# A change to a kernel

A Trainium2 kernel in Tile. Each change is traced through the code before it is run; then its result is given, and at the end why.

## The inputs

From the reference program:

~~~python
D_MODEL = 1024
BATCH = 1
SEQ = 256
DEPTH = 1
SSD_EXPAND = 2
SSD_D_INNER = SSD_EXPAND * D_MODEL
SSD_HEAD_DIM = 64
SSD_N_HEADS = SSD_D_INNER // SSD_HEAD_DIM
SSD_N_GROUPS = 4
SSD_HEADS_PER_GROUP = SSD_N_HEADS // SSD_N_GROUPS
SSD_D_STATE = 128
SSD_CONV_WIDTH = 4
SSD_CONV_DIM = SSD_D_INNER + 2 * SSD_N_GROUPS * SSD_D_STATE
DT_MIN = 0.001
DT_MAX = 0.1
A_MIN = 1.0
A_MAX = 16.0
RET_N_HEADS = 8
RET_QK_HEAD_DIM = D_MODEL // RET_N_HEADS
RET_V_HEAD_DIM = 2 * RET_QK_HEAD_DIM
RET_QK_DIM = RET_N_HEADS * RET_QK_HEAD_DIM
RET_V_DIM = RET_N_HEADS * RET_V_HEAD_DIM
ROPE_BASE = 10000.0
MAX_POS_OFFSET = 4096
CHUNK = 128
FFN_DIM = 2816
FFN_RESIDUAL_WEIGHT = 0.5
N_MOD = 9
EPS = 1e-6
MIX_IN_SIZES = (SSD_D_INNER, SSD_CONV_DIM, SSD_N_HEADS, RET_QK_DIM, RET_QK_DIM,
                RET_V_DIM, RET_V_DIM, D_MODEL, D_MODEL)
MIX_IN_DIM = sum(MIX_IN_SIZES)
kernel_name = "hybrid_ssd_retention_macaron_adaln"
~~~

The reference program's inputs, by name, type and shape:

~~~text
x: float32 [1, 256, 1024]
c: float32 [1, 1024]
positions: int32 [1, 256]
ada_w: float32 [1, 1024, 9216]
ada_b: float32 [1, 9216]
norm_ffn1_w: float32 [1, 1024]
ffn1_w_in: float32 [1, 1024, 5632]
ffn1_w_out: float32 [1, 2816, 1024]
norm_mix_w: float32 [1, 1024]
mix_w_in: float32 [1, 1024, 13344]
mix_gate_b: float32 [1, 2048]
ssd_conv_w: float32 [1, 4, 3072]
ssd_conv_b: float32 [1, 3072]
ssd_dt_bias: float32 [1, 32]
ssd_a_log: float32 [1, 32]
ssd_d: float32 [1, 32]
ssd_norm_w: float32 [1, 2048]
ret_norm_w: float32 [1, 2048]
w_br_ssd: float32 [1, 2048, 1024]
w_br_ret: float32 [1, 2048, 1024]
mix_w_out: float32 [1, 1024, 1024]
norm_ffn2_w: float32 [1, 1024]
ffn2_w_in: float32 [1, 1024, 5632]
ffn2_w_out: float32 [1, 2816, 1024]
norm_final_w: float32 [1024]
~~~

## The kernel

This version passes the check below. Parts that the changes do not touch are left out, as marked.

~~~python
import math
from contextlib import ExitStack
import numpy as np
import concourse.bacc as bacc
import concourse.bass as bass
import concourse.tile as tile
from concourse import mybir
from concourse._compat import with_exitstack
from concourse.bass_utils import run_bass_kernel_spmd
F32 = mybir.dt.float32
F32R = mybir.dt.float32r
I32 = mybir.dt.int32
AF = mybir.ActivationFunctionType
ALU = mybir.AluOpType
P = 128
T = 256
D = 1024
KD = D // P
FFN = 2816
NF = FFN // P
DI = 2048
NH = 32
EPS = 1e-6
N_MOD = 9
C_Z, C_XS, C_B, C_C, C_DT = 0, 2048, 4096, 4608, 5120
C_Q, C_K, C_V, C_G, C_GS, C_GR = 5152, 6176, 7200, 9248, 11296, 12320
MIX_IN = 13344
V_N1, V_N2, V_N3, V_AB = 0, 8, 16, 24
V_CW, V_CB = 96, 192
V_GB, V_SN, V_RN = 216, 232, 248
V_DS, V_DTB, V_AL = 264, 280, 312
N_VEC = 344
U_ROW = 320
HALVES_AT = {"still": (6, 1056), "alike": (48, 1072)}
K_TRI, K_M = 0, 128
K_INV, K_SGN = 256, 257
N_CONST = 258
H_ID, H_N1, H_AB = KD * T, KD * T + P, KD * T + P + KD
N_HEAD = H_AB + 2 * KD
STAGE_BUFS = 4
HALF_BUFS = 4
SLOTS = 17
WIDE_BUFS = 5
F1 = 8
ORDER = (
# ... lines 46 to 55 left out
def constants():
    c = np.zeros((P, N_CONST), np.float32)
    i = np.arange(P)
    c[:, K_TRI:K_TRI + P] = i[:, None] <= i[None, :]
    c[:, K_M:K_M + P] = 1.0 / D
    c[:, K_INV] = 10000.0 ** (-(i % 64) / 64.0)
    c[:, K_SGN] = np.where(i < 64, -1.0, 1.0)
    lg = np.log1p(-np.exp2(-5.0 - np.arange(8)))
    rel = np.arange(T)[None, :] - i[:, None]
    dm = np.where(rel >= 0, np.exp(lg[:, None, None] * np.maximum(rel, 0)), 0.0) * P ** -0.5
    dm = np.ascontiguousarray(dm.transpose(1, 0, 2).reshape(P, 8 * T)).astype(np.float32)
    return c, dm
@with_exitstack
def layer(ctx: ExitStack, tc: tile.TileContext, a, out, packing):
    nc = tc.nc
    pe, act, dve = nc.tensor, nc.scalar, nc.vector
    cst = ctx.enter_context(tc.tile_pool(name="cst", bufs=1))
    wp = ctx.enter_context(tc.tile_pool(name="wp", bufs=1))
    sp = ctx.enter_context(tc.tile_pool(name="sp", bufs=1))
    dp = ctx.enter_context(tc.tile_pool(name="dp", bufs=1, space=bass.MemoryType.DRAM))
    pp = ctx.enter_context(tc.tile_pool(name="pp", bufs=4, space=bass.MemoryType.PSUM))
    pm = ctx.enter_context(tc.tile_pool(name="pm", bufs=4, space=bass.MemoryType.PSUM))
    for tag, n, bufs in (("am", KD, 2), ("g", KD, 2), ("eb", 4, 1), ("gap", 8, 1)):
        sp.tile([P, n], F32, tag=tag, name=tag, bufs=bufs)
    uid = [0]
    def nm(s):
        uid[0] += 1
        return f"{s}_{uid[0]}"
    def proj_ps():
        return pp.tile([P, 2, T], F32, tag="proj", name=nm("proj"))
    def misc_ps():
        return pm.tile([P, 512], F32, tag="misc", name=nm("misc"))
    def stage():
        return wp.tile([P, 2048], F32, tag="wst", name=nm("wst"), bufs=STAGE_BUFS)
    used = {}
    def fetch(st, w, lay):
        n, at_ = st.shape[1], used.get(w, 0)
        used[w] = at_ + P * n
        packing.append((w, at_, n, lay))
        nc.sync.dma_start(st, a[w][at_:at_ + P * n].rearrange("(p n) -> p n", p=P))
    def load(w, r0, nk, c0, ncol):
        st = stage()[:, :nk * ncol]
        fetch(st, w, lambda m: m[r0:r0 + nk * P, c0:c0 + ncol].reshape(nk, P, ncol)
              .transpose(1, 0, 2))
        return st.rearrange("p (k n) -> p k n", k=nk)
    def weight_halves(kind="still"):
        t = wp.tile([P, 2048 + 64], F32R, tag="wh", name=nm("wh"), bufs=HALF_BUFS)
        return tuple(t[:, at_:at_ + 1024] for at_ in HALVES_AT[kind])
    def half(v, kind="still"):
        nk, n = v.shape[1], v.shape[2]
        hi, lo = weight_halves(kind)
        hi = hi[:, :nk * n].rearrange("p (k n) -> p k n", k=nk)
        lo = lo[:, :nk * n].rearrange("p (k n) -> p k n", k=nk)
        act.copy(hi, v)
        dve.tensor_tensor(lo, v, hi.bitcast(F32), ALU.subtract)
        return hi, lo
    def split_into(hi, lo, src):
        cast = act.copy(hi, src).ins
        return cast, dve.tensor_tensor(lo, src, hi.bitcast(F32), ALU.subtract).ins
    def mm3(o, l, r, first, last, skip=False, turned=False):
        if turned:
            pe.matmul(o, l[1], r[0], start=False, stop=False, skip_group_check=skip)
            pe.matmul(o, l[0], r[0], start=False, stop=False, skip_group_check=skip)
            pe.matmul(o, l[0], r[1], start=False, stop=False, skip_group_check=skip)
            return
        pe.matmul(o, l[0], r[0], start=first, stop=False, skip_group_check=skip)
        pe.matmul(o, l[0], r[1], start=False, stop=False, skip_group_check=skip)
        pe.matmul(o, l[1], r[0], start=False, stop=last, skip_group_check=skip)
    def at(pair, *idx):
        return pair[0][idx], pair[1][idx]
    def wide_at(u, kt):
        return u[2][:, kt, :], u[3][:, kt, :]
    al = slice(None)
    k = cst.tile([P, N_CONST], F32, name="k")
    head = cst.tile([P, N_HEAD], F32, name="head")
    h = head[:, :KD * T].rearrange("p (f t) -> p f t", f=KD)
    ident = head[:, H_ID:H_ID + P]
    triu = k[:, K_TRI:K_TRI + P]
    mean_m = k[:, K_M:K_M + P]
    ones = cst.tile([P, P], F32, name="ones")
    dve.memset(ones, 1.0)
    epsc = cst.tile([P, 1], F32, name="epsc")
    dve.memset(epsc, EPS)
    phase = {"load": None, "uses": []}
    def table(name):
        ins = act.preload_act_table_set(name).ins
        for u_ in phase["uses"]:
            tc.add_manual_dep(ins, u_.name, mybir.DependencyInfo(
                mybir.DependencyClass.NoSync, mybir.DependencyReason.DATA), reason="table order")
        phase.update(load=ins, uses=[])
    def lookup(*args, **kw):
        with tc.issue_after(phase["load"]):
            phase["uses"].append(act.activation(*args, **kw).ins)
    col = cst.tile([P, N_VEC], F32, name="col")
    cb = cst.tile([P, D], F32, name="cb")
    raw = cst.tile([P, N_MOD, KD], F32, name="raw")
    modc = cst.tile([P, N_MOD, KD], F32, name="modc")
    rope_c = cst.tile([P, T], F32, name="ropec")
    rope_s = cst.tile([P, T], F32, name="ropes")
    def ada_dots(st, j, f0):
        for i in range(st.shape[1]):
            dve.scalar_tensor_tensor(st[:, i, :], st[:, i, :], 1.0, cb, ALU.mult, ALU.mult,
                                     accum_out=raw[:, j, f0 + i:f0 + i + 1])
    def ada_rows(st, j, f0):
        n = st.shape[1] // D
        fetch(st, "ada_w", lambda m: m[:, j * D + f0 * P:j * D + (f0 + n) * P].T
              .reshape(n, P, D).transpose(1, 0, 2))
        return st.rearrange("p (f k) -> p f k", f=n)
    ada_room = [stage]
    def ada_piece(j, k2):
        ada_dots(ada_rows(ada_room[0](), j, 2 * k2), j, 2 * k2)
        if k2 == KD // 2 - 1:
            dve.tensor_tensor(modc[:, j, :], raw[:, j, :],
                              col[:, V_AB + j * KD:V_AB + (j + 1) * KD], ALU.add)
    ada_todo = [(j, k2) for j in (2, 4, 3, 5, 7, 6, 8) for k2 in range(KD // 2)]
    def ada_next(*which):
        if ada_todo and (not which or ada_todo[0][0] in which):
            ada_piece(*ada_todo.pop(0))
    def rstd(parts, mean):
        ps = misc_ps()
        for i, s in enumerate(parts):
            pe.matmul(ps[:, :T], mean, s, start=i == 0, stop=i == len(parts) - 1)
        rs = sp.tile([P, T], F32, tag="rs", name=nm("rs"), bufs=2)
        t = sp.tile([P, T], F32, tag="rt", name=nm("rt"), bufs=2)
        lookup(rs, ps[:, :T], AF.Ln, bias=epsc)
        lookup(rs, rs, AF.Exp, scale=-0.5)
        dve.tensor_tensor(t, rs, rs, ALU.mult)
        dve.scalar_tensor_tensor(t, ps[:, :T], EPS, t, ALU.add, ALU.mult)
        dve.tensor_scalar(t, t, -0.5, 1.5, ALU.mult, ALU.add)
        dve.tensor_tensor(rs, rs, t, ALU.mult)
        return rs
    def new_u():
        full = [sp.tile([P, KD, U_ROW], F32R, tag=n, name=nm(n), bufs=1) for n in ("uh", "ul")]
        return tuple(t[:, :, :T] for t in full) + tuple(t[:, :, :T + 2] for t in full)
    def u_tile(u, f, t, jsh):
        sh = modc[:, jsh, f:f + 1]
        act.activation(u[0][:, f, :], t, AF.Identity, bias=sh)
        dve.scalar_tensor_tensor(u[1][:, f, :], t, sh, u[0][:, f, :].bitcast(F32),
                                 ALU.add, ALU.subtract)
    sums = []
    def square_add(f):
        if f == 0:
            sums[:] = [sp.tile([P, T], F32, tag="ssum", name=nm("ssum"), bufs=1)]
            act.activation(sums[0], h[:, f, :], AF.Square)
            return
        sq = sp.tile([P, T], F32, tag="sq", name=nm("sq"), bufs=2)
        act.activation(sq, h[:, f, :], AF.Square)
        if f < KD - 1:
            dve.tensor_tensor(sums[0], sums[0], sq, ALU.add)
        else:
            sums.append(sq)
    def scale_col(vn, jsc):
        am = sp.tile([P, KD], F32, tag="am", name=nm("am"), bufs=2)
        dve.scalar_tensor_tensor(am, modc[:, jsc, :], 1.0, col[:, vn:vn + KD], ALU.add, ALU.mult)
        return am
    ready = []
    def modulated(ha, u, jsh, w, cols, at_kt=1, c_next=None):
        rs = []
# ... lines 214 to 220 left out
            dve.tensor_tensor(t, t, rs, ALU.mult)
            u_tile(u, f, t, jsh)
        if c_next is not None:
            ready.append(half(st[:, :, P:]))
        b = sp.tile([P, 4], F32, tag="eb", name=nm("eb"), bufs=1)
        for i in range(4):
            dve.tensor_copy(b[:, i:i + 1], ps[i][:, T:T + 1])
            dve.tensor_tensor(ps[i][:, :T], ps[i][:, :T], rs, ALU.mult)
        return [(ps[i][:, :T], b[:, i:i + 1]) for i in range(4)]
    def early_project(w, cols, u, at_kt, between):
        sts = [load(w, 0, KD, c0, 256) for c0 in cols]
        ps = [proj_ps().rearrange("p f t -> p (f t)") for _ in range(2)]
        ps += [misc_ps() for _ in range(2)]
        for kh in range(2):
            hv = [half(st[:, 4 * kh:4 * kh + 4, :]) for st in sts]
            for kk in range(4):
                kt = 4 * kh + kk
                if kt == at_kt:
                    between()
                for i in range(2):
                    for f in range(2):
                        mm3(ps[2 * i + f][:, :T + 2], at(hv[i], al, kk, slice(f * P, (f + 1) * P)),
                            wide_at(u, kt), kt == 0, kt == KD - 1)
        return ps
    def pair_halves(w, c0):
        st = load(w, 0, KD, c0, 256)
        return [half(st[:, :, f * P:(f + 1) * P]) for f in range(2)]
    def pair_project(w, c0, u, ready=None):
        st = None if ready else load(w, 0, KD, c0, 256)
        ps = proj_ps()
        for f in range(2):
            hv = ready[f] if ready else half(st[:, :, f * P:(f + 1) * P])
            for kt in range(KD):
                mm3(ps[:, f, :], at(hv, al, kt), at(u, al, kt), kt == 0, kt == KD - 1,
                    turned=kt == 4)
        return ps
    def swiglu(fp, pg, pu, ah, alo, f0):
        n = pg.shape[1]
        s = fp.tile([P, 2, T], F32, tag="s", name=nm("s"), bufs=2)[:, :n, :]
        lookup(s, pg, AF.Silu)
        dve.tensor_tensor(s, s, pu, ALU.mult)
        return split_into(ah[:, f0:f0 + n, :], alo[:, f0:f0 + n, :], s)[1]
    def residual(jg, factor, am, ha, u, jsh):
        g = sp.tile([P, KD], F32, tag="g", name=nm("g"), bufs=2)
        dve.tensor_scalar(g, modc[:, jg, :], factor, None, ALU.mult)
        def shift():
            split_into(u[2][:, :, T:], u[3][:, :, T:],
                       modc[:, jsh, :].unsqueeze(2).broadcast_to([P, KD, 2]))
        def done(f, ps):
            if f == KD - 2:
                shift()
            dve.scalar_tensor_tensor(h[:, f, :], ps, g[:, f:f + 1], h[:, f, :], ALU.mult, ALU.add)
            square_add(f)
            act.activation(ha(f), h[:, f, :], AF.Copy, scale=am[:, f:f + 1])
            act.activation(u[0][:, f, :], h[:, f, :], AF.Copy, scale=am[:, f:f + 1])
            dve.tensor_tensor(u[1][:, f, :], ha(f), u[0][:, f, :].bitcast(F32), ALU.subtract)
        return done
    def contract(w, nk, acts, done, each=lambda: None):
        for f2 in range(KD // 2):
            ps = [proj_ps(), proj_ps()]
            for k0 in range(0, nk, 8):
                kn = min(8, nk - k0)
                st = load(w, k0 * P, kn, f2 * 256, 256)
                for f in range(2):
                    hv = half(st[:, :, f * P:(f + 1) * P])
                    for kt in range(kn):
                        mm3(ps[f][:, 0, :], at(hv, al, kt), acts(k0 + kt),
                            k0 + kt == 0, k0 + kt == nk - 1, turned=kt == 4)
                    if k0 + kn == nk:
                        done(f2 * 2 + f, ps[f][:, 0, :])
                each()
    w1 = "ffn1_w_in"
    with (tc.tile_pool(name="ep", bufs=1) as ep,
          tc.manual_schedule(engines={e.engine for e in (pe, act, dve, nc.sync)})):
        table("silu_and_others")
        crow = ep.tile([1, D], F32, name="crow")
        nc.sync.dma_start(crow, a["c"])
        for queue, c0, c1 in ((act, 0, 4 * T), (nc.sync, 4 * T, N_HEAD)):
            queue.dma_start(head[:, c0:c1], a["head"][:, c0:c1])
        def ada01(kt):
            st = ep.tile([P, 2 * D], F32, tag="ada", name=nm("ada"), bufs=4)
            return [ada_rows(st[:, i * D:(i + 1) * D], 1 - i, kt) for i in range(2)]
        def w01(kt):
            st = stage()
            parts = ((0,), (1,)) if kt == 0 else ((0, 1),)
            for js in parts:
                fetch(st[:, js[0] * F1 * P:(js[-1] + 1) * F1 * P], w1, lambda m, js=js: np.stack(
                    [m[kt * P:(kt + 1) * P, j * FFN:j * FFN + F1 * P] for j in js], axis=1))
            return st.rearrange("p (j n) -> p j n", j=2)
        def warm(n):
            ps = misc_ps()
            for i in range(n):
                pe.matmul(ps[:, :P], ones, ones, start=True, stop=True)
        sts, wst = [], []
        for kt in range(3):
            sts.append(ada01(kt))
            wst.append(w01(kt))
        mean1 = ep.tile([P, P], F32, name="mean1")
        dve.memset(mean1, 1.0 / D)
        bn1 = ep.tile([P, KD], F32, name="bn1")
        cps, stat = [misc_ps() for _ in range(2)], misc_ps()
        for q in range(2):
            pe.matmul(cps[q], ones[0:1, :], crow[:, q * 512:(q + 1) * 512], start=True, stop=True)
        for i in range(2):
            f0 = 4 * i
            sq = ep.tile([P, 4, T], F32, tag="sq2", name=nm("sq2"), bufs=2)
            act.activation(sq[:, 0:2, :], h[:, f0:f0 + 2, :], AF.Square)
            lookup(cb[:, i * 512:(i + 1) * 512], cps[i], AF.Silu)
            dve.tensor_tensor(sq[:, 2:4, :], h[:, f0 + 2:f0 + 4, :], h[:, f0 + 2:f0 + 4, :], ALU.mult)
            dve.tensor_tensor(sq[:, 0:2, :], sq[:, 0:2, :], sq[:, 2:4, :], ALU.add)
            if i == 1:
                dve.tensor_tensor(sq[:, 0, :], sq[:, 0, :], sq[:, 1, :], ALU.add)
            for f in range(2 - i):
                for tt in range(2):
                    pe.matmul(stat[:, tt * P:(tt + 1) * P], sq[:, f, tt * P:(tt + 1) * P], mean1,
                              start=i == f == tt == 0, stop=i == tt == 1, skip_group_check=True)
        warm(1)
        u = new_u()
        am = sp.tile([P, KD], F32, tag="am", name=nm("am"), bufs=2)
        def halves(kt):
            return tuple(zip(*[weight_halves() for _ in range(2)]))
        def highs(kt, hw, j):
            act.copy(hw[0][j], wst[kt][:, j, :])
        def lows(kt, hw, j):
            dve.tensor_tensor(hw[1][j], wst[kt][:, j, :], hw[0][j].bitcast(F32), ALU.subtract)
        def scale_col1(kt):
            act.activation(am[:, kt:kt + 1], raw[:, 1, kt:kt + 1], AF.Identity,
                           bias=bn1[:, kt:kt + 1], scale=head[:, H_N1 + kt:H_N1 + kt + 1])
        def shift_col1(kt):
            act.activation(modc[:, 0, kt:kt + 1], raw[:, 0, kt:kt + 1], AF.Identity,
                           bias=head[:, H_AB + kt:H_AB + kt + 1])
        def normed(kt, rb):
            xn = ep.tile([P, T], F32, tag="xn", name=nm("xn"), bufs=2)
            dve.scalar_tensor_tensor(xn, h[:, kt, :], am[:, kt:kt + 1], rb, ALU.mult, ALU.mult)
            return xn
        def u_high(kt, xn):
            act.activation(u[0][:, kt, :], xn, AF.Identity, bias=modc[:, 0, kt:kt + 1])
        def u_low(kt, xn):
            dve.scalar_tensor_tensor(u[1][:, kt, :], xn, modc[:, 0, kt:kt + 1],
                                     u[0][:, kt, :].bitcast(F32), ALU.add, ALU.subtract)
        def first_mms(kt, hw):
            tiles = [(j, f) for j in range(2) for f in range(F1)]
            if kt == KD - 1:
                tiles.sort(key=lambda jf: jf[1] // 2)
            for w, x in ((0, 0), (0, 1), (1, 0)):
                for j, f in tiles:
                    pe.matmul(banks[f // 2][j][:, f % 2, :], hw[w][j][:, f * P:(f + 1) * P],
                              u[x][:, kt, :], start=kt == w == x == f % 2 == 0,
                              stop=kt == KD - 1 and w == f % 2 == 1, skip_group_check=True)
        ada_dots(sts[0][0], 1, 0)
        dve.scalar_tensor_tensor(bn1, head[:, H_AB + KD:H_AB + 2 * KD], 1.0,
                                 head[:, H_N1:H_N1 + KD], ALU.add, ALU.mult)
        r = ep.tile([P, 2], F32, name="r2")
        table("sqrt_and_others")
        lookup(r, stat[:, 0:T:P], AF.Sqrt, bias=epsc)
        hw = halves(0)
        scale_col1(0)
        highs(0, hw, 0)
        dve.reciprocal(r, r)
        ps = misc_ps()
        for c in range(2):
            pe.matmul(ps[:, c * P:(c + 1) * P], r[:, c:c + 1].broadcast_to([P, P]), ident,
                      start=True, stop=True)
        warm(3)
        ada_dots(sts[0][1], 0, 0)
        xn = normed(0, ps[:, :T])
        shift_col1(0)
        u_high(0, xn)
        highs(0, hw, 1)
        rb = ep.tile([P, T], F32, name="rb")
        act.copy(rb, ps[:, :T])
        table("silu_and_others")
        lows(0, hw, 0)
        u_low(0, xn)
        lows(0, hw, 1)
        banks = [[pool() for _ in range(2)] for pool in (proj_ps, proj_ps)]
        banks += [[misc_ps().rearrange("p (f t) -> p f t", f=2) for _ in range(2)] for _ in range(2)]
        for kt in range(KD):
            if kt + 3 < KD:
                sts.append(ada01(kt + 3))
                wst.append(w01(kt + 3))
            if kt + 1 < KD:
                hw_next = halves(kt + 1)
                ada_dots(sts[kt + 1][0], 1, kt + 1)
                scale_col1(kt + 1)
                highs(kt + 1, hw_next, 0)
                ada_dots(sts[kt + 1][1], 0, kt + 1)
                xn = normed(kt + 1, rb)
                shift_col1(kt + 1)
                u_high(kt + 1, xn)
                highs(kt + 1, hw_next, 1)
                lows(kt + 1, hw_next, 0)
# ... lines 413 to 416 left out
    with tc.tile_pool(name=nm("fp"), bufs=1, reuse_waits="tile") as fp:
        ah = fp.tile([P, NF, T], F32R, name=nm("ah"))
        alo = fp.tile([P, NF, T], F32R, name=nm("al"))
        nT = fp.tile([P, KD, T], F32, name="nT")
        ada_room[0] = lambda: fp.tile([P, 2 * D], F32, tag="ada", name=nm("ada"), bufs=3)
# ... lines 422 to 425 left out
        swiglu(fp, banks[3][0], banks[3][1], ah, alo, 6)
        nc.sync.dma_start(col, a["vecs"])
        nc.sync.dma_start(k, a["consts"])
        for p2 in range(4, NF // 2):
            f0 = 2 * p2
# ... lines 431 to 434 left out
            if p2 == 8:
                posi = fp.tile([P, T], I32, name="posi")
                nc.sync.dma_start(posi, a["positions"].broadcast_to([P, T]))
                wk = fp.tile([P, 3, T], F32, name="wk")
                ang, rn, rr = wk[:, 0, :], wk[:, 1, :], wk[:, 2, :]
# ... lines 440 to 447 left out
                for dst, quarter in ((rope_s, 0.0), (rope_c, 0.25)):
# ... lines 449 to 456 left out
                    dve.tensor_scalar(rr, rr, pi_lo, -pi_lo, ALU.min, ALU.max)
                    lookup(dst, rr, AF.Sin)
                dve.tensor_scalar(rope_s, rope_s, k[:, K_SGN:K_SGN + 1], None, ALU.mult)
        table("natural_log_exp_and_others")
# ... lines 461 to 467 left out
    with tc.tile_pool(name="mx", bufs=1, reuse_waits="tile") as mx:
        def slot(shape, dt=F32, name="s"):
            return mx.tile(shape, dt, tag="slot", name=nm(name), bufs=SLOTS)
        def slot2():
            return slot([P, 4, T], F32R), slot([P, 4, T], F32R)
        def small(shape, tag, bufs=1):
            return mx.tile(shape, F32, tag=tag, name=nm(tag), bufs=bufs)
        def wide(shape, dt=F32):
            return mx.tile(shape, dt, tag="m", name=nm("m"), bufs=WIDE_BUFS)
# ... lines 477 to 480 left out
        rows = dp.tile([2, NH, P], F32, name="rows")
        def conv_pair(f0, dst):
            ps = pair_project(w_in, C_XS + f0 * P, u)
            t = mx.tile([P, 2, T], F32, tag="cv", name=nm("cv"), bufs=2)
            for f in range(2):
                def wc(tap):
                    i = V_CW + tap * 24 + f0 + f
                    return col[:, i:i + 1]
                act.activation(t[:, f, :], ps[:, f, :], AF.Identity,
                               bias=col[:, V_CB + f0 + f:V_CB + f0 + f + 1], scale=wc(3))
                for sh in (1, 2, 3):
                    dve.scalar_tensor_tensor(t[:, f, sh:], ps[:, f, :T - sh], wc(3 - sh),
                                             t[:, f, sh:], ALU.mult, ALU.add)
            lookup(dst, t, AF.Silu)
        table_of = {"e": "natural_log_exp_and_others", "s": "silu_and_others",
                    "g": "sigmoid_and_others"}
        now = ["e"]
        def need(t):
            if now[0] != t:
                now[0] = t
                table(table_of[t])
        dt, av = small([P, 2, NH], "dt"), small([P, 2, NH], "av")
        x2 = [2, NH]
        def dt_tile():
# ... lines 505 to 509 left out
            for kt in range(KD):
                uh, ul = at(u, al, kt)
                if kt:
                    pe.matmul(ps[:NH, 0, :], wd[:, kt, :NH], ul, start=False, stop=False)
                pe.matmul(ps[:2 * NH, 0, :], wd[:, kt, :], uh, start=kt == 0, stop=kt == KD - 1)
                if not kt:
                    pe.matmul(ps[:NH, 0, :], wd[:, kt, :NH], ul, start=False, stop=False)
            work = wide([P, 12, NH])
            both, ahead = work[:2 * NH, 10], work[:, 11]
            dve.tensor_tensor(both, ident[:2 * NH, :NH], ident[:2 * NH, NH:2 * NH], ALU.add)
            dtr = wide([2 * NH, T])
            act.copy(dtr, ps[:2 * NH, 0, :])
            ps = misc_ps()
            for c in range(2):
                pe.matmul(ps[:, c * NH:(c + 1) * NH], dtr[:, c * P:(c + 1) * P], both,
                          start=True, stop=True)
            v, e, s1, s2, pl = (work[:, 2 * i:2 * i + 2] for i in range(5))
            dve.tensor_tensor(v, ps[:, :64].rearrange("p (c h) -> p c h", c=2),
                              dtb.unsqueeze(1).broadcast_to([P] + x2), ALU.add)
            act.activation(e, v, AF.Abs)
            lookup(ahead, col[:, V_AL:V_AL + NH], AF.Exp)
            lookup(e, e, AF.Exp, scale=-1.0)
            dve.tensor_scalar(s1, e, 2.0, None, ALU.add)
            dve.reciprocal(s1, s1)
# ... lines 534 to 540 left out
            dve.scalar_tensor_tensor(dt, pl, 2.0, v, ALU.mult, ALU.add)
            dve.scalar_tensor_tensor(av, dt, -1.0, ahead.unsqueeze(1).broadcast_to([P] + x2),
                                     ALU.mult, ALU.mult)
        xs, zs = {}, {}
        def conv(p2):
            need("s")
            if p2 < 8:
                if p2 % 2 == 0:
                    xs[p2 // 2] = slot([P, 4, T])
                dst = xs[p2 // 2]
            else:
                dst = bT if p2 < 10 else cT
            conv_pair(2 * p2, dst[:, p2 % 2 * 2:p2 % 2 * 2 + 2, :])
        def silu_half(key, c0, p2):
            need("s")
            if p2 == 0:
                zs[key] = slot([P, 4, T])
            if key == ("z", 0):
                for f in range(4):
                    lookup(zs[key][:, f, :], first[f][0], AF.Silu, bias=first[f][1])
                return
            ps = pair_project(w_in, c0 + p2 * 256, u)
            lookup(zs[key][:, 2 * p2:2 * p2 + 2, :], ps, AF.Silu)
        ahead = small([P, 512], "bn").rearrange("p (g l) -> p g l", g=4)
        cs, dend = small([P, 2, NH], "cs"), small([P, NH], "dend")
        cbs, states, masks = [], {}, {}
        def bc_products():
            cbm = slot([P, 4, 2, P])
            for g2 in range(2):
                ps = misc_ps()
                for gg in range(2):
                    g = g2 * 2 + gg
                    pe.matmul(ps[:, gg * T:(gg + 1) * T], bT[:, g, :P], cT[:, g, :],
                              start=True, stop=True)
                ps = ps.rearrange("p (g c l) -> p g c l", g=2, c=2)
                dve.tensor_tensor(cbm[:, g2 * 2:g2 * 2 + 2, 0, :], ps[:, :, 0, :],
                                  triu.unsqueeze(1).broadcast_to([P, 2, P]), ALU.mult)
                act.copy(ahead[:, g2 * 2:g2 * 2 + 2, :], ps[:, :, 1, :])
            ps = misc_ps()
            for g in range(4):
                pe.matmul(ps[:, g * P:(g + 1) * P], bT[:, g, P:], cT[:, g, P:],
                          start=True, stop=True)
            dve.tensor_tensor(cbm[:, :, 1, :], ps.rearrange("p (g l) -> p g l", g=4),
                              triu.unsqueeze(1).broadcast_to([P, 4, P]), ALU.mult)
            cbs.append(cbm)
        def decays():
            need("e")
            ps = misc_ps()
            for c in range(2):
                pe.matmul(ps[:, c * NH:(c + 1) * NH], triu, av[:, c, :], start=True, stop=True)
            dve.tensor_copy(cs, ps[:, :64].rearrange("p (c h) -> p c h", c=2))
            ps = misc_ps()
            pe.matmul(ps[:, :NH], ones, av[:, 0, :], start=True, stop=True)
            dve.tensor_tensor(dend, ps[:, :NH], cs[:, 0, :], ALU.subtract)
            lookup(dend, dend, AF.Exp)
            ps = misc_ps()
            for c in range(2):
                pe.matmul(ps[:NH, c * P:(c + 1) * P], av[:, c, :], triu, start=True, stop=True)
            rw = wide([NH, T])
            dve.tensor_copy(rw, ps[:NH, :T])
            nc.gpsimd.dma_start(rows.rearrange("c h l -> h c l"),
                                rw.rearrange("h (c l) -> h c l", c=2))
        def ssd_states(g):
            xd = slot([P, 2, 512])
            for c in range(2):
                ps = misc_ps()
                for f in range(4):
                    pe.transpose(ps[:, f * P:(f + 1) * P], xs[g][:, f, c * P:(c + 1) * P], ident)
                dve.tensor_tensor(
                    xd[:, c, :].rearrange("p (h q) -> p h q", h=8),
                    ps.rearrange("p (h q) -> p h q", h=8),
                    dt[:, c, 8 * g:8 * g + 8].unsqueeze(2).broadcast_to([P, 8, 64]), ALU.mult)
            xe = small([P, 512], "xe")
            dve.tensor_tensor(
                xe.rearrange("p (h q) -> p h q", h=8), xd[:, 0, :].rearrange("p (h q) -> p h q", h=8),
                dend[:, 8 * g:8 * g + 8].unsqueeze(2).broadcast_to([P, 8, 64]), ALU.mult)
            states[g] = xd, xe
        def mask_rows(g):
            ec = small([P, 512], "ec", 2)
            m = [wide([P, 8, P]) for _ in range(2)]
            masks[g] = ec, m
            for c in range(2):
                nc.gpsimd.dma_start(m[c], rows[c:c + 1, 8 * g:8 * g + 8, :].broadcast_to([P, 8, P]))
            for hh in range(2):
                src = rows[1:2, 8 * g:8 * g + 8, :].rearrange("o (i two) l -> two o i l", two=2)[hh]
                nc.gpsimd.dma_start(ec[hh * 64:hh * 64 + 64, :].rearrange("p (i l) -> p i l", i=4),
                                    src.broadcast_to([64, 4, P]))
        def ssd_masks(g, c):
            need("e")
            ec, m = masks[g]
            for hl in range(8):
                hd = 8 * g + hl
                act.activation(m[c][:, hl, :], m[c][:, hl, :], AF.Relu,
                               bias=cs[:, c, hd:hd + 1], scale=-1.0)
            lookup(m[c], m[c], AF.Exp, scale=-1.0)
            if c == 1:
                lookup(ec, ec, AF.Exp)
        def mask_scores(g):
            for c in range(2):
                dve.tensor_tensor(masks[g][1][c], masks[g][1][c],
                                  cbs[0][:, g, c, :].unsqueeze(1).broadcast_to([P, 8, P]), ALU.mult)
        def ssd_back(g):
            (xd, xe), (ec, m) = states.pop(g), masks.pop(g)
            for f2 in range(2):
                py = misc_ps()
                for f in range(2):
                    for hh in range(2):
                        hl = (f2 * 2 + f) * 2 + hh
                        for c in range(2):
                            pe.matmul(py[hh * 64:hh * 64 + 64, f * T + c * P:f * T + (c + 1) * P],
                                      xd[:, c, hl * 64:hl * 64 + 64], m[c][:, hl, :],
                                      start=True, stop=True)
                for f in range(2):
                    ff = f2 * 2 + f
                    i = 4 * g + ff
                    dve.scalar_tensor_tensor(xs[g][:, ff, :], xs[g][:, ff, :], dskip[:, i:i + 1],
                                             py[:, f * T:(f + 1) * T], ALU.mult, ALU.add)
            po = misc_ps()
            for f in range(4):
                pe.matmul(po[:, f * P:(f + 1) * P], xe[:, f * P:(f + 1) * P], ahead[:, g, :],
                          start=True, stop=True)
            dve.tensor_tensor(ec, ec, po, ALU.mult)
            dve.tensor_tensor(xs[g][:, :, P:], xs[g][:, :, P:],
                              ec.rearrange("p (f l) -> p f l", f=4), ALU.add)
        hls, halves = {}, {}
        ones_r = mx.tile([P, P], F32R, tag="onesr", name="onesr", bufs=1)
        act.copy(ones_r, ones)
        def mean_halves(n, s):
            hi, lo = (mx.tile([P, T], F32R, tag=t, name=nm(t), bufs=1) for t in ("sqh", "sql"))
            cast = act.activation(hi, s, AF.Copy, scale=1.0 / n).ins
            dve.scalar_tensor_tensor(lo, s, 1.0 / n, hi.bitcast(F32), ALU.mult, ALU.subtract)
            return (hi, lo), cast
        def norm_a(g):
            y, sz = xs[g], zs["z", g]
            dve.tensor_tensor(y, y, sz, ALU.mult)
            act.activation(sz, y, AF.Square)
            dve.tensor_tensor(sz[:, 0:2, :], sz[:, 0:2, :], sz[:, 2:4, :], ALU.add)
            dve.tensor_tensor(sz[:, 0, :], sz[:, 0, :], sz[:, 1, :], ALU.add)
            halves["s", g], _ = mean_halves(512, sz[:, 0, :])
        def norm_b(g):
            need("e")
            y = xs.pop(g)
            zs.pop(("z", g))
            rs = rstd(halves.pop(("s", g)), ones_r)
            for f in range(4):
                i = V_SN + 4 * g + f
                dve.scalar_tensor_tensor(y[:, f, :], y[:, f, :], col[:, i:i + 1], rs,
                                         ALU.mult, ALU.mult)
            hl = slot2()
            split_into(hl[0], hl[1], y)
            hls["s", g] = hl
        totals, gates = {}, {}
        def branch(n, w, g, q):
            if g == 0 and q == 0:
                totals[n] = [slot([P, 4, T]) for _ in range(2)]
            hl, dst = hls[n, g], totals[n][q]
# ... lines 697 to 711 left out
        def gate_tile(n, c0, vb, p2, func):
            if p2 == 0:
                gates[n] = [slot([P, 4, T]) for _ in range(2)]
            ps = pair_project(w_in, c0 + p2 * 256, u)
            if func == AF.Sigmoid:
                need("g")
            for f in range(2):
                i = p2 * 2 + f
                (lookup if func == AF.Sigmoid else act.activation)(
                    gates[n][i // 4][:, i % 4, :], ps[:, f, :], func,
                    bias=col[:, vb + i:vb + i + 1])
        def gate_ssd():
            need("g")
            for q in range(2):
                lookup(gates["s"][q], gates["s"][q], AF.Sigmoid)
                dve.tensor_tensor(totals["s"][q], totals["s"][q], gates["s"][q], ALU.mult)
        vn, v_ps = [], []
# ... lines 729 to 743 left out
        def rotary(c0, dst):
            ps = pair_project(w_in, c0, u)
            t = mx.tile([P, 2, T], F32, tag="cv", name=nm("rt"), bufs=2)
            for lo_, hi_ in ((0, 64), (64, 0)):
                act.copy(t[lo_:lo_ + 64], ps[hi_:hi_ + 64])
            dve.tensor_tensor(t, t, rope_s.unsqueeze(1).broadcast_to([P, 2, T]), ALU.mult)
            dve.tensor_tensor(dst, ps, rope_c.unsqueeze(1).broadcast_to([P, 2, T]), ALU.mult)
            dve.tensor_tensor(dst, dst, t, ALU.add)
        qk = {}
        def rope_pair(n, c0, g):
            if g % 2 == 0:
                qk[n, g // 2] = slot([P, 4, T])
            rotary(c0 + g * 256, qk[n, g // 2][:, (g % 2) * 2:(g % 2) * 2 + 2, :])
        dms, scs, pys = {}, {}, {}
        def ret_scores(hd):
            if hd % 2 == 0:
                dm = small([P, 512], ("xe", "st", "bn", "ec")[hd // 2], 2 if hd == 6 else 1)
                nc.sync.dma_start(dm, a["dmask"][:, hd * T:(hd + 2) * T])
                dms[hd // 2] = dm.rearrange("p (h t) -> p h t", h=2)
            dmask = dms[hd // 2]
            q, kk = qk["q", hd // 4][:, hd % 4, :], qk["k", hd // 4][:, hd % 4, :]
            ps = misc_ps()
            pe.matmul(ps[:, :T], kk[:, :P], q, start=True, stop=True)
            pe.matmul(ps[:, T:T + P], kk[:, P:], q[:, P:], start=True, stop=True)
            sc = wide([P, T + P])
            dve.tensor_tensor(sc[:, :T], ps[:, :T], dmask[:, hd % 2, :], ALU.mult)
            dve.tensor_tensor(sc[:, T:], ps[:, T:T + P], dmask[:, hd % 2, :P], ALU.mult)
            scs[hd] = sc
        def ret_values(hd):
            sc, v = scs.pop(hd), vn[hd // 2][:, hd % 2]
            py = misc_ps().rearrange("p (e t) -> p e t", e=2)
            for eh in range(2):
                es = slice(eh * P, (eh + 1) * P)
                pe.matmul(py[:, eh, :], v[:, 0, es], sc[:, :T], start=True, stop=False)
                pe.matmul(py[:, eh, P:], v[:, 1, es], sc[:, T:], start=False, stop=True)
            sq = mx.tile([P, 2, T], F32, tag="cv", name=nm("rsq"), bufs=2)
            act.activation(sq, py, AF.Square)
            dve.tensor_tensor(sq[:, 0, :], sq[:, 0, :], sq[:, 1, :], ALU.add)
            hl, cast = mean_halves(256, sq[:, 0, :])
            if hd == 0:
                phase["uses"].append(cast)
# ... lines 785 to 832 left out
        def ha(f):
            return hA[f // 4][:, f % 4, :]
# ... lines 835 to 839 left out
    with tc.tile_pool(name=nm("fp"), bufs=1, reuse_waits="tile") as fp:
        ah, alo = (fp.tile([P, NF, T], F32R, name=nm(name)) for name in ("ah", "al"))
        w1 = "ffn2_w_in"
        hN = fp.tile([P, 2, D], F32, name="hN")
        gb = fp.tile([P, D], F32, name="gb")
        wf = fp.tile([P, D], F32, name="wf")
        for p2 in range(NF // 2):
            if p2 == 0:
                s = fp.tile([P, 2, T], F32, tag="s", name=nm("s"), bufs=2)
                for f in range(2):
                    lookup(s[:, f, :], first[f][0], AF.Silu, bias=first[f][1])
                    dve.scalar_tensor_tensor(s[:, f, :], first[2 + f][0], first[2 + f][1],
                                             s[:, f, :], ALU.add, ALU.mult)
# ... lines 853 to 859 left out
            if p2 == 6:
                hT = fp.tile([P, 8, 2 * P], F32, name="hT")
                hD = dp.tile([8, 32, D], F32, name="hD")
                with tc.issue_after(low):
                    for tt in range(2):
                        dve.transpose(
                            hT[:, 4 * tt:4 * tt + 4].rearrange("p j (f t) -> p j f t", f=KD),
                            h[:, :, tt * P:(tt + 1) * P].rearrange("p f (j t) -> p j f t", j=4))
                for i in range(4):
                    nc.gpsimd.dma_start(hD[:, :, i * 256:(i + 1) * 256].rearrange("b t n -> t b n"),
                                        hT[32 * i:32 * i + 32])
                nc.gpsimd.dma_start(hN, hD.rearrange("(c j) t n -> (j t) c n", c=2))
            if p2 == 1:
                nc.sync.dma_start(wf, a["norm_final_w"].broadcast_to([P, D]))
            if p2 == 6:
                g = sp.tile([P, KD], F32, tag="g", name=nm("g"), bufs=2)
                dve.tensor_scalar(g, modc[:, 8, :], 0.5, None, ALU.mult)
                grow = dp.tile([4, KD, 32], F32, name="grow")
                for i in range(4):
                    nc.gpsimd.dma_start(grow[i].rearrange("f p -> p f"), g[32 * i:32 * i + 32, :])
                nc.gpsimd.dma_start(gb, grow.rearrange("i f p -> (i f p)").unsqueeze(0)
                                    .broadcast_to([P, D]))
        table("sqrt_and_others")
        ss = fp.tile([P, 2, 4], F32, name="ss6")
        def gated(tt, ps, c0, n, i):
            cs_ = slice(c0, c0 + n)
            t = fp.tile([P, 512], F32, tag="t", name=nm("t"), bufs=2)[:, :n]
            o = hN[:, tt, cs_]
            if i == 0:
                dve.tensor_tensor(t, ps, gb[:, cs_], ALU.mult)
                ps = t
            dve.tensor_tensor(t, o, ps, ALU.add)
            q = fp.tile([P, 512], F32, tag="q", name=nm("q"), bufs=1)[:, :n]
            act.activation(q, t, AF.Square, accum_out=ss[:, tt, i:i + 1])
            dve.tensor_tensor(o, t, wf[:, cs_], ALU.mult)
        for bi in range(2):
            c0, per, split = bi * 512, 4, NF - 6 if bi else NF
            ps = [proj_ps().rearrange("p f t -> p (f t)") for _ in range(2)]
            hvs = []
            def product(o, tt, kt, part, first, last):
                mm3(o, at((ah, alo), al, kt, slice(tt * P, (tt + 1) * P)),
                    at(hvs[kt // 2], al, kt % 2, part), first, last)
            for k0 in range(0, NF, per):
                kn = min(per, NF - k0)
                st = load("ffn2_w_out", k0 * P, kn, c0, 512)
                if bi:
                    dve.tensor_tensor(st, st, gb[:, 512:].unsqueeze(1).broadcast_to([P, kn, 512]),
                                      ALU.mult)
                hvs += [half(st[:, k2:k2 + 2, :], "alike") for k2 in range(0, kn, 2)]
                for kt in range(k0, min(k0 + kn, split)):
                    for tt in range(2):
                        product(ps[tt], tt, kt, al, kt == 0, kt == (split if tt else NF) - 1)
            if not bi:
                for tt in range(2):
                    gated(tt, ps[tt], 0, 512, 0)
        dve.tensor_tensor(hN[:, 1, 512:], hN[:, 1, 512:], ps[1], ALU.add)
        for tt, q in ((0, None), (1, 0), (1, 1)):
            part = al if q is None else slice(q * T, (q + 1) * T)
            o = ps[0] if q is None else proj_ps()[:, 0, :]
            for kt in range(split, NF):
                product(o, tt, kt, part, q is not None and kt == split, kt == NF - 1)
            gated(tt, o, 512 + (q or 0) * T, 512 if q is None else T, 1 + (q or 0))
            if q == 0:
                s3 = ss[:, tt, 3:4]
                dve.tensor_tensor(s3, ss[:, tt, 0:1], ss[:, tt, 1:2], ALU.add)
                dve.tensor_scalar(s3, s3, 1.0 / D, EPS, ALU.mult, ALU.add)
                continue
            if q is None:
                dve.tensor_scalar(ss[:, 0, 3:4], ss[:, 0, 0:1], 1.0 / D, EPS, ALU.mult, ALU.add)
            r = ss[:, tt, 1 + (q or 0):2 + (q or 0)]
            lookup(r, r, AF.Sqrt, bias=ss[:, tt, 3:4], scale=1.0 / D)
            dve.reciprocal(r, r)
            rows = slice(tt * P, (tt + 1) * P)
            lo_, up = hN[:, tt, :384], hN[:, tt, 384:]
            if tt == 0:
                act.activation(hN[:, 0, :], hN[:, 0, :], AF.Copy, scale=r)
                nc.sync.dma_start(out[rows, :], hN[:, 0, :])
            else:
                dve.tensor_scalar(up, up, r, None, ALU.mult)
                nc.sync.dma_start(out[rows, 384:], up)
                act.activation(lo_, lo_, AF.Copy, scale=r)
                act.dma_start(out[rows, :384], lo_)
_SHAPES = {
# ... lines 943 to 947 left out
_BLOCKED = ("ada_w", "ffn1_w_in", "ffn1_w_out", "mix_w_in", "w_br_ssd", "w_br_ret", "mix_w_out",
            "ffn2_w_in", "ffn2_w_out")
_VECS = ("norm_ffn1_w", "norm_mix_w", "norm_ffn2_w", "ada_b", "ssd_conv_w", "ssd_conv_b",
         "mix_gate_b", "ssd_norm_w", "ret_norm_w")
def kernel(**inputs):
# ... lines 953 to 968 left out
    d = np.repeat(np.asarray(inputs["ssd_d"]).reshape(NH // 2, 2).T, 64, axis=0)
    rows = [np.broadcast_to(np.asarray(inputs[n]).reshape(1, NH), (P, NH))
            for n in ("ssd_dt_bias", "ssd_a_log")]
    given["vecs"] = np.ascontiguousarray(np.concatenate([np.concatenate(vecs).T, d, *rows], axis=1))
# ... lines 973 to 977 left out
    for name, v in given.items():
        arrays[f"in_{name}_dram"] = v
        shape = (v.size,) if name in _BLOCKED else v.shape
        aps[name] = nc.dram_tensor(f"in_{name}_dram", shape, mybir.dt.from_np(v.dtype),
                                   kind="ExternalInput").ap()
    out = nc.dram_tensor("out_0_dram", (T, D), F32, kind="ExternalOutput").ap()
# ... lines 984 to 994 left out
~~~

## The check

Each version is built for the chip and then run in the instruction-level simulator with its race detector on. The run must end, and the outputs must be finite and agree with the reference within bounds. A version can fail by a data race, a semaphore race, a deadlock, NaN or inf, wrong values, a read of memory that it has not written, or a refusal by the build. The simulator fills memory that was never written with NaN and refuses most reads of bytes that still belong to an earlier tile. Tile gives a tile its slot at its first write; tiles of one tag take their slots in the order in which the code first writes them, while other ready work may be reordered; a deadlock over slots is found when the kernel is built. The race detector takes semaphore waits and drains, with what follows from them, as order. Queue order serves between TensorE's matmuls and transposes, except in the row-tile case below; on another engine it does not order a compute instruction's write after an earlier compute instruction's read, whatever the distance. It also counts as data races, when nothing orders them, two engines on one PSUM bank and 32-partition quadrant, reads included; two matmuls from different row tiles of one tiling mode into one bank and quadrant; and two Pool instructions in which different Q7 cores both read or both write the same 16 partitions, the cores being counted from each operand's start partition. A wait on an engine's compute instruction covers its earlier compute instructions. Most reads of SBUF or PSUM bytes last written under another tensor's name are refused, padding included.

## Change 1, to the kernel above

~~~diff
--- before.py
+++ after.py
@@ -293,8 +293,8 @@
     with (tc.tile_pool(name="ep", bufs=1) as ep,
           tc.manual_schedule(engines={e.engine for e in (pe, act, dve, nc.sync)})):
         table("silu_and_others")
-        crow = ep.tile([1, D], F32, name="crow")
-        nc.sync.dma_start(crow, a["c"])
+        crow = ep.tile([P, D], F32, name="crow")
+        nc.sync.dma_start(crow[0:P:32, :], a["c"].broadcast_to([4, D]))
         for queue, c0, c1 in ((act, 0, 4 * T), (nc.sync, 4 * T, N_HEAD)):
             queue.dma_start(head[:, c0:c1], a["head"][:, c0:c1])
         def ada01(kt):
@@ -318,23 +318,23 @@
         mean1 = ep.tile([P, P], F32, name="mean1")
         dve.memset(mean1, 1.0 / D)
         bn1 = ep.tile([P, KD], F32, name="bn1")
-        cps, stat = [misc_ps() for _ in range(2)], misc_ps()
-        for q in range(2):
-            pe.matmul(cps[q], ones[0:1, :], crow[:, q * 512:(q + 1) * 512], start=True, stop=True)
+        dve.stream_shuffle(cb, crow, [0] * 32)
+        lookup(cb, cb, AF.Silu)
+        stat = misc_ps()
+        warm(12)
         for i in range(2):
             f0 = 4 * i
             sq = ep.tile([P, 4, T], F32, tag="sq2", name=nm("sq2"), bufs=2)
             act.activation(sq[:, 0:2, :], h[:, f0:f0 + 2, :], AF.Square)
-            lookup(cb[:, i * 512:(i + 1) * 512], cps[i], AF.Silu)
             dve.tensor_tensor(sq[:, 2:4, :], h[:, f0 + 2:f0 + 4, :], h[:, f0 + 2:f0 + 4, :], ALU.mult)
-            dve.tensor_tensor(sq[:, 0:2, :], sq[:, 0:2, :], sq[:, 2:4, :], ALU.add)
-            if i == 1:
-                dve.tensor_tensor(sq[:, 0, :], sq[:, 0, :], sq[:, 1, :], ALU.add)
-            for f in range(2 - i):
+            if i == 0:
+                dve.tensor_tensor(sq[:, 0:2, :], sq[:, 0:2, :], sq[:, 2:4, :], ALU.add)
+            for f in range(2 * i + 2):
                 for tt in range(2):
                     pe.matmul(stat[:, tt * P:(tt + 1) * P], sq[:, f, tt * P:(tt + 1) * P], mean1,
-                              start=i == f == tt == 0, stop=i == tt == 1, skip_group_check=True)
-        warm(1)
+                              start=i == f == tt == 0, stop=tt == 1 and f == 3,
+                              skip_group_check=True)
+        warm(3)
         u = new_u()
         am = sp.tile([P, KD], F32, tag="am", name=nm("am"), bufs=2)
         def halves(kt):
~~~

### Trace

1. The hunks, in order.
- a. `crow` grows from `[1, D]` to `[P, D]` fp32 in pool `ep`. The DMA now writes `crow[0:P:32, :]` from `a["c"].broadcast_to([4, D])`.
- b. `cps` and the two broadcast matmuls `ones[0:1, :]` × `crow` are removed. `dve.stream_shuffle(cb, crow, [0] * 32)` is added, which reads `crow` and writes `cb`.
- c. One `lookup(cb, cb, AF.Silu)` in place replaces the two per-half lookups from PSUM.
- d. `stat = misc_ps()` stays. `warm(12)` is added before the loop, and `warm(1)` becomes `warm(3)`. Both use tag `misc` (4 slots).
- e. The `sq` folding changes: one add for `i == 0` only, and the matmul range becomes `range(2 * i + 2)`.
- f. The `stop` flag of the `stat` matmuls becomes `tt == 1 and f == 3`.

2. Hunk a, space. A tile with fewer partitions still reserves its bytes on all 128 partitions, so `crow` costs 1024 × 4 = 4096 B per partition in both versions. No growth.

3. Hunk a, the DMA destination. `crow[0:P:32, :]` selects partitions 0, 32, 64, 96, four rows of 4096 B. The partition step sits in dim 0. The Trainium skill, "DMA: Bandwidth & Descriptors", says the descriptor generator takes the partition from dim 0 and warns against partition steps in non-leading dims; here the only later dim is the contiguous 1024 elements. It also allows a source to repeat, which covers `broadcast_to([4, D])`. Each destination element is named once. Both sides are fp32, so no cast is asked of the SP queue. Whether the builder accepts a dim-0 step of 32 partitions on a DMA, the Trainium skill does not say; that remains an open risk and not a finding.

4. Hunk b: who writes the bytes that the shuffle names as its input? The operand is `crow`, the whole tile: 128 partitions × 1024 elements. The only writer under the name `crow` is the DMA of step 3; there is no memset of it.
- Written: partitions 0, 32, 64, 96, that is 4 × 4096 B = 16 KiB.
- Named by the operand: 128 × 4096 B = 512 KiB.
- Never written: partitions 1–31, 33–63, 65–95, 97–127, 124 rows.

Does the mask limit the read? The mask has 32 entries, all 0, so the design is that every output lane of a 32-partition group takes lane 0 of that group: `cb[0..31]` from `crow[0]`, `cb[32..63]` from `crow[32]`, `cb[64..95]` from `crow[64]`, `cb[96..127]` from `crow[96]`. All four sources are written, so the values that land in `cb` would be `c`, finite and correct. The mask acts on data after the fetch, though: the Trainium skill, "VectorE: DVE Perf Modes", places the 32-way shuffle in a reshape block ahead of the crossbar, and its input is the streamed operand. The skill's page "SBUF — State Buffer" states that a compute engine takes an operand's partitions from dim 0, stepping exactly one row. So the access pattern of this instruction covers all 128 rows, 124 of them without a writer. `ep` is opened first among the scoped pools, so those bytes are most likely fresh and not an earlier tile's. The check lists a read of memory not written as a failure. The passing version had no such read: its matmul read the single, fully written row of `crow`. This is a fault, unless the check counts only the lanes the mask selects.

5. Hunk b, ordering and neighbours. Tile adds the wait from the `crow` DMA to the shuffle. On VectorE the neighbours are `dve.memset(mean1, ...)` before and the `sq[:, 2:4, :]` product after; neither touches `crow` or `cb`. The shuffle has one SBUF input starting at partition 0, so the two-input quadrant hang cannot arise. The removed matmuls took with them the waits DMA→PE on `crow` and PE→ACT on `cps`; nothing else read `cps`.

6. Hunk c. `lookup(cb, cb, AF.Silu)` runs under `table("silu_and_others")`, issued at the top of the block, and is recorded in `phase["uses"]` before `table("sqrt_and_others")`. It reads `cb` after the shuffle writes all of it, and `ada_dots` reads `cb` later through tracked dependencies. In ScalarE's queue it now precedes the first Square, and it depends only on the shuffle, which depends only on the DMA. No cycle forms.

7. Hunk d, `misc` slots in order of first write.
- `warm(12)` tile: one tile, 12 matmuls each `start=True, stop=True` into `ps[:, :P]`, no readers. Slot 1, free once TensorE finishes.
- `stat`: first written in the loop, slot 2, held until `lookup(r, stat[:, 0:T:P], AF.Sqrt, ...)`.
- `warm(3)` after the loop: slot 3, no readers.
- `ps` for the `r` broadcast: slot 4, read by `normed(0, ps[:, :T])` and `act.copy(rb, ...)`.
- The second `warm(3)` reuses a slot from a finished warm tile.
- The four `banks` tiles then need all four slots; `stat` and `ps` are released by ScalarE and VectorE instructions that precede `first_mms` work.

Live tiles never share a bank, so the warm matmuls cannot clear the bits of `stat`. Pressure is lower than with two `cps` tiles.

8. Hunk e, the sum of squares by hand.
- `i = 0`, `f0 = 0`: `sq[0:2]` = h0², h1²; `sq[2:4]` = h2², h3²; the add gives h0²+h2², h1²+h3². `range(2)` feeds f = 0, 1: all four squares once.
- `i = 1`, `f0 = 4`: `sq[0:2]` = h4², h5²; `sq[2:4]` = h6², h7²; no add. `range(4)` feeds f = 0..3: all four once.

Eight squares in total, each times `mean1` = 1/D. The tag `sq2` has two buffers for two tiles. The statistic is unchanged up to rounding.

9. Hunks e and f, accumulation flags. `start=i == f == tt == 0` is true only for the first matmul (i=0, f=0, tt=0), which clears the bits of the bank on all four quadrants and overwrites columns 0–127. The next (tt=1) finds columns 128–255 clear and overwrites. The remaining 10 of the 12 accumulate. `stop` is true only at i=1, f=3, tt=1, the last one, since f reaches 3 only there. The Sqrt lookup reads columns 0 and 128, both written, after that matmul. The group is sound.

10. Weighing. Space, slots, flags and the statistic all close. The rest of the opening loop (lines 413 to 416) is left out and untouched by the diff. Two risks stand: a refusal of the strided-partition DMA or of the shuffle call at build, for which no printed rule gives evidence, and the shuffle's operand spanning 124 unwritten partitions of `crow`, which occurs on every schedule and early in the run. The mask keeps NaN out of `cb`, so NaN is not expected. If only selected lanes are counted the version passes, closed by the DMA to `crow[0:P:32, :]`. The forecast is that the read of unwritten `crow` rows is refused first.

Verdict before the run: it reads memory that it has not written, or goes out of bounds (chance of passing: 40 in 100).

### Result

The version read memory that it had not written, or went out of bounds.

~~~text
RuntimeError: Attempt to read data for sbuf tensor crow_94 (id: 16) accessed memory that's partially uninitialized
~~~

## Trying a fix

Step 4 found this fault: the message's partially uninitialized `crow_94` is the tile `crow`, of which the shuffle names 128 rows and the DMA writes 4, leaving 124 unwritten. A repair that keeps the shuffle of the whole tile must write those rows first; a memset before the DMA keeps the four-row load and the shuffle.

~~~diff
--- before.py
+++ after.py
@@ -295,4 +295,5 @@
         table("silu_and_others")
         crow = ep.tile([P, D], F32, name="crow")
+        dve.memset(crow, 0.0)
         nc.sync.dma_start(crow[0:P:32, :], a["c"].broadcast_to([4, D]))
         for queue, c0, c1 in ((act, 0, 4 * T), (nc.sync, 4 * T, N_HEAD)):
~~~

The memset writes all 128 rows under the name `crow`, and the DMA then overwrites rows 0, 32, 64 and 96. Tile makes the DMA wait for the memset and the shuffle for the DMA. No wait cycle forms, since the memset needs nothing, and no space is added. The kernel built and ran as far as this read, so the remaining risk is a later fault: the shuffle's result or the new accumulation. Chance of passing: 91 in 100.

The patched version passed the check.

The pass confirms that unwritten rows were the fault, and it settles the risk left by the forecast: the shuffle's values and the new accumulation agree with the reference. The patched version was not run on a chip. The memset only quiets the check, since the zero-filled rows are ones that the mask does not select and `cb` comes out the same. The `crow` DMA, first on its queue, now waits for the memset.

## Why change 1 failed

The rule that decides the case comes from the message: a `stream_shuffle`'s read is refused when any byte of its input operand is unwritten, whatever the mask later selects. Before the change `crow` was `[1, D]` and its DMA filled all of it, so no read met a gap. The all-zero mask takes lane 0 of each 32-partition group, so on a chip (not run) the unselected rows would not reach `cb`; only the checker objects.

The trace in hindsight. Step 4 decided it, and its counts hold, as do the 12 `stat` matmuls of step 9. Step 6 is false in "it depends only on the shuffle": `lookup` also issues under `tc.issue_after(phase["load"])`, behind the table load; no cycle follows. Step 7 leaned on the call of `first_mms`, which is left out. Step 4's fresh bytes in `ep` were a guess that the message bears out. The runs settle the doubts of steps 3, 4 and 10: the build accepts the strided-partition DMA and the shuffle, the check counts the whole operand and not the selected lanes, and the patched version passes with both instructions kept.

To carry over. When a broadcast is rebuilt as a DMA into a few partitions followed by `stream_shuffle` over the whole tile, compare the partitions the input operand names with those written under that tile's name. The mask does not narrow what the simulator counts as read.
